# A change to a kernel

A Trainium2 kernel in raw Bass. Each change is traced through the code before it is run; then its result is given, and at the end why.

## The inputs

From the reference program:

~~~python
D_MODEL = 1024
BATCH = 1
SEQ = 2048
DEPTH = 1
CHUNK = 64
D_MIX = D_MODEL
HEAD_DIM = 64
D_ATTN = D_MIX // 2
N_Q_HEADS = D_ATTN // HEAD_DIM
N_KV_HEADS = 2
Q_PER_KV = N_Q_HEADS // N_KV_HEADS
WINDOW = 128
WINDOW_CHUNKS = WINDOW // CHUNK
ROPE_THETA = 500000.0
ROPE_DIM = HEAD_DIM // 4
D_CONV = D_MIX - D_ATTN
CONV_WIDTH = 31
D_FF = 2816
FFN_CONV_WIDTH = 3
LN_EPS = 1e-5
ALPHA = (2.0 * DEPTH) ** 0.25
BETA = (8.0 * DEPTH) ** -0.25
Q_END = N_Q_HEADS * HEAD_DIM
K_END = Q_END + N_KV_HEADS * HEAD_DIM
V_END = K_END + N_KV_HEADS * HEAD_DIM
D_IN = V_END + 2 * D_CONV
MAX_POS_OFFSET = 100000
kernel_name = "hymba_conformer_swa_sink_convffn_deepnorm"
_drawn_inputs = setup_inputs
def setup_inputs(seed: int = 0) -> dict:
    key = jax.random.key(seed)
    ks = jax.random.split(key, 20)
    f32 = jnp.float32
    L = DEPTH
    def nrm(k, shape, scale):
        return jax.random.normal(k, shape, f32) * scale
    x = jax.random.normal(ks[0], (BATCH, SEQ, D_MODEL), f32)
    offsets = jax.random.randint(ks[1], (BATCH, 1), 0, MAX_POS_OFFSET, dtype=jnp.int32)
    positions = offsets + jnp.arange(SEQ, dtype=jnp.int32)[None, :]
    in_ln_g = 1.0 + nrm(ks[2], (D_MODEL,), 0.02)
    in_ln_b = nrm(ks[3], (D_MODEL,), 0.02)
    col_scale = jnp.concatenate([jnp.ones((K_END,), f32),
                                 jnp.full((V_END - K_END,), BETA, f32),
                                 jnp.ones((D_IN - V_END,), f32)])
    w_in = nrm(ks[4], (L, D_MODEL, D_IN), D_MODEL ** -0.5) * col_scale
    sinks = nrm(ks[5], (L, N_Q_HEADS), 0.5)
    conv_w = nrm(ks[6], (L, CONV_WIDTH, D_CONV), CONV_WIDTH ** -0.5)
    conv_b = nrm(ks[7], (L, D_CONV), 0.02)
    conv_ln_g = 1.0 + nrm(ks[8], (L, D_CONV), 0.02)
    conv_ln_b = nrm(ks[9], (L, D_CONV), 0.02)
    w_o = nrm(ks[10], (L, D_MIX, D_MODEL), BETA * D_MIX ** -0.5)
    ln1_g = 1.0 + nrm(ks[11], (L, D_MODEL), 0.02)
    ln1_b = nrm(ks[12], (L, D_MODEL), 0.02)
    w_up = nrm(ks[13], (L, D_MODEL, 2 * D_FF), D_MODEL ** -0.5)
    ffn_conv_w = nrm(ks[14], (L, FFN_CONV_WIDTH, 2 * D_FF), FFN_CONV_WIDTH ** -0.5)
    ffn_conv_b = nrm(ks[15], (L, 2 * D_FF), 0.02)
    w_down = nrm(ks[16], (L, D_FF, D_MODEL), BETA * D_FF ** -0.5)
    ln2_g = 1.0 + nrm(ks[17], (L, D_MODEL), 0.02)
    ln2_b = nrm(ks[18], (L, D_MODEL), 0.02)
    return {"x": x, "positions": positions, "in_ln_g": in_ln_g, "in_ln_b": in_ln_b,
            "w_in": w_in, "sinks": sinks, "conv_w": conv_w, "conv_b": conv_b,
            "conv_ln_g": conv_ln_g, "conv_ln_b": conv_ln_b, "w_o": w_o,
            "ln1_g": ln1_g, "ln1_b": ln1_b, "w_up": w_up, "ffn_conv_w": ffn_conv_w,
            "ffn_conv_b": ffn_conv_b, "w_down": w_down, "ln2_g": ln2_g, "ln2_b": ln2_b}
def setup_inputs(seed=0):
    import zlib
    import numpy as np
    out = dict(_drawn_inputs(seed))
    spreads = {}
    factors = {'in_ln_b': 2.818,
     'sinks': 64.0,
     'conv_b': 6.649,
     'conv_ln_g': 8.0,
     'conv_ln_b': 21.428,
     'ln1_g': 2.698,
     'ln1_b': 2.759,
     'ffn_conv_b': 6.421,
     'ln2_g': 8.2,
     'ln2_b': 8.342}
    for name, (base, spread) in spreads.items():
        noise = np.random.default_rng([zlib.crc32(name.encode()), seed]).standard_normal(out[name].shape)
        drawn = base * np.exp(spread * noise) if base else spread * noise
        out[name] = __import__('jax').numpy.asarray(drawn.astype(out[name].dtype))
    for name, factor in factors.items():
        out[name] = (out[name] * factor).astype(out[name].dtype)
    return out
~~~

## The kernel

This version passes the check below. Parts that the changes do not touch are left out, as marked.

~~~python
from contextlib import ExitStack
import numpy as np
import concourse.bass as bass
from concourse import mybir
F32 = mybir.dt.float32
F32R = mybir.dt.float32r
I32 = mybir.dt.int32
ALU = mybir.AluOpType
ACT = mybir.ActivationFunctionType
AX = mybir.AxisListType
P = 128
SEQ = 2048
D = 1024
# ... lines 14 to 22 left out
FTAPS = 3
EPS = 1e-5
ROT = HEAD // 4
# ... lines 26 to 28 left out
NT = SEQ // P
BLK = 512
NB = SEQ // BLK
RB = BLK // P
CT = DC // P
QT = QKV // P
FT = DFF // P
# ... lines 36 to 57 left out
class Count:
    def __init__(self, sem, eng):
        self.sem, self.eng, self.base, self.n = sem, eng, 0, 0
    def inc(self, ins):
        ins.then_inc(self.sem, 1)
        self.n += 1
        return self.n
    def wait(self, n=None):
        self.eng.wait_ge(self.sem, self.base + (self.n if n is None else n))
def row_to_all(ap):
    return ap.rearrange("(o n) -> o n", o=1).broadcast_to([P, ap.shape[0]])
def refine_rstd(nc, chain, rstd, v, y, t):
    chain.wait()
    chain.inc(nc.vector.tensor_tensor(t, y, y, ALU.mult))
    chain.wait()
    chain.inc(nc.vector.scalar_tensor_tensor(out=t, in0=t, scalar=-0.5, in1=v, op0=ALU.mult, op1=ALU.mult))
    chain.wait()
    chain.inc(nc.vector.scalar_tensor_tensor(out=rstd, in0=t, scalar=1.5, in1=y, op0=ALU.add, op1=ALU.mult))
def phase_project(nc, x, positions, ln_g, ln_b, w_tiles, par, con, h_scr, qkv_scr, conv_scr, trig_scr):
    ctx = ExitStack()
    with ctx:
        def sb(name, shape, dt=F32):
            return ctx.enter_context(nc.sbuf_tensor(name, shape, dt))
        used = []
        def sem(name):
            used.append(ctx.enter_context(nc.semaphore(name)))
            return used[-1]
# ... lines 85 to 98 left out
        g_bc, b_bc = gb[:, 0, :], gb[:, 1, :]
# ... lines 100 to 103 left out
        stat = sb("a_stat", [P, RB, 2, 6])
        mv = sb("a_mv", [P, RB, 2])
        vs = sb("a_vs", [P, 5, RB])
        veps, root, inv, tmp, rstd = (vs[:, k, :] for k in range(5))
# ... lines 108 to 120 left out
        norm_ok, scaled_ok, h_ok = sem("a_norm"), sem("a_scaled"), sem("a_h")
# ... lines 122 to 135 left out
        def _(sp):
# ... lines 137 to 148 left out
            def store(n, r):
                sp.wait_ge(h_ok, RB * n + (r + 1))
                sp.dma_start(h_scr[bass.ds(RB * n + r, 1), :, :].rearrange("o p d -> p (o d)"), hs[r]).then_inc(h_st[r], 16)
# ... lines 152 to 166 left out
        def _(act):
# ... lines 168 to 173 left out
            def norm(n, r):
                act.wait_ge(nmr_ok, n + 1)
                if not (isinstance(n, int) and n == 0):
                    act.wait_ge(h_st[r], n * 16)
                nc.scalar.activation(hs[r], xs[:, r, :], ACT.Identity, bias=nmr[:, r:r + 1],
                                     scale=rstd[:, r:r + 1]).then_inc(norm_ok, 1)
# ... lines 180 to 288 left out
        def _(pool):
            nc.gpsimd.memset(half_pi[:], float(np.pi / 2)).then_inc(half_pi_ok, 1)
            nc.gpsimd.memset(glu[:, 0, 0:HALO], 0.0).then_inc(glu_ok, 1)
            def weights_lo(s, slot):
                pool.wait_ge(whi_ok, s + 1)
                nc.gpsimd.tensor_tensor(w_lo[:, slot, :, :], w_raw[:, slot, :, :], w_hi[:, slot, :, :].bitcast(F32),
                                        ALU.subtract).then_inc(wlo_ok, 1)
            def add_bias(n, r):
                pool.wait_ge(scaled_ok, RB * n + (r + 1))
                nc.gpsimd.tensor_tensor(hs[r], hs[r], b_bc, ALU.add).then_inc(h_ok, 1)
            def gate(e, slot, col):
                pool.wait_ge(mm_free, e + 3)
                v = glu[:, slot, bass.ds(col, BLK)]
                nc.gpsimd.tensor_tensor(v, v, sig[:], ALU.mult).then_inc(glu_ok, 1)
# ... lines 303 to 323 left out
            pool.wait_ge(tp_ok, NT)
            nc.gpsimd.memset(glu[:, 1, 0:HALO], 0.0).then_inc(pad_ok, 1)
            def tap_sums(j, at):
                for i in range(at * ACT_TAPS // 2, (at + 1) * ACT_TAPS // 2):
# ... lines 328 to 334 left out
                    nc.gpsimd.tensor_tensor(p, p, prod[:, i % 2, :], ALU.add).then_inc(part_ok, 1)
# ... lines 336 to 347 left out
        def _(dve):
# ... lines 349 to 355 left out
            def block_stats(n):
                chain.wait()
# ... lines 358 to 360 left out
                chain.wait()
                nc.vector.tensor_scalar(veps, mv[:, :, 1], EPS, None, ALU.add).then_inc(veps_ok, 1)
# ... lines 363 to 366 left out
                chain.wait()
                nc.vector.scalar_tensor_tensor(out=nmr[:], in0=mv[:, :, 0], scalar=-1.0, in1=rstd, op0=ALU.mult,
                                               op1=ALU.mult).then_inc(nmr_ok, 1)
                assert chain.n == STEPS
            def scale(n, r):
                dve.wait_ge(norm_ok, RB * n + (r + 1))
                nc.vector.tensor_tensor(hs[r], hs[r], g_bc, ALU.mult).then_inc(scaled_ok, 1)
            def lo_of(n, r):
                dve.wait_ge(hi_ok, RB * n + (r + 1))
                at = bass.ds((RB * n + r) * P, P)
                nc.vector.tensor_tensor(hT_lo[:, :, at], tp[r % 2], hT_hi[:, :, at].bitcast(F32), ALU.subtract).then_inc(lo_ok, 1)
# ... lines 378 to 404 left out
            seq = Count(ang_seq, dve)
            dve.wait_ge(pos_ld, 16 * (ROT // 2 + 1))
            seq.inc(nc.vector.tensor_copy(ang[:], pos[:]))
            seq.wait()
            seq.inc(nc.vector.tensor_scalar(ang[:], ang[:], freq[:, 0:1], None, ALU.mult))
            seq.wait()
            seq.inc(nc.vector.tensor_scalar(turns[:], ang[:], 1 / TWO_PI, ROUND, ALU.mult, ALU.add))
            seq.wait()
            seq.inc(nc.vector.tensor_scalar(turns[:], turns[:], ROUND, None, ALU.subtract))
            for pi_k in (PI_1, PI_2, PI_3):
                seq.wait()
                seq.inc(nc.vector.scalar_tensor_tensor(out=ang[:], in0=turns[:], scalar=-pi_k, in1=ang[:], op0=ALU.mult, op1=ALU.add))
            seq.wait()
            nc.vector.tensor_scalar(ang[:], ang[:], BELOW_PI, -BELOW_PI, ALU.min, ALU.max).then_inc(ang_ok, 1)
            dve.wait_ge(ang_ok, 1)
            nc.vector.scalar_tensor_tensor(out=turns[:], in0=ang[:], scalar=-1.0, in1=ang[:], op0=ALU.mult, op1=ALU.max).then_inc(ang_ok, 1)
            dve.wait_ge(pad_ok, 1)
            with dve.Fori(0, CT) as j:
# ... lines 423 to 425 left out
                for k in range(ACT_TAPS, TAPS):
# ... lines 427 to 429 left out
                    else:
                        chain.wait()
# ... lines 432 to 434 left out
                chain.wait()
                dve.wait_ge(part_ok, (ACT_TAPS - 1) * NB * (j + 1) + 2)
                dve.wait_ge(conv_free, 16 * (j + 1))
                nc.vector.tensor_tensor(conv_out[:, bass.ds(j % 2, 1), :].rearrange("p o t -> p (o t)"), acc[:], part,
                                        ALU.add).then_inc(conv_ok, 1)
        @block.tensor
        def _(pe):
# ... lines 442 to 470 left out
            pe.wait_ge(lo_ok, NT)
# ... lines 472 to 503 left out
def phase_mix(nc, trig_scr, par, con, w_o, ln_g, ln_b, h_scr, qkv_scr, conv_scr, h1_scr, h1T_scr):
    ctx = ExitStack()
    with ctx:
        def sb(name, shape, dt=F32):
            return ctx.enter_context(nc.sbuf_tensor(name, shape, dt))
        def ps(name, shape):
            return ctx.enter_context(nc.psum_tensor(name, shape, F32))
        def sem(name):
            return ctx.enter_context(nc.semaphore(name))
# ... lines 513 to 520 left out
        g_bc, b_bc = sb("m_g", [P, D]), sb("m_b", [P, D])
# ... lines 522 to 539 left out
        stat, mv = sb("m_stat", [P, 2, 6]), sb("m_mv", [P, 2])
        lv, ly, lt, lr = (sb(f"m_l{k}", [P, 1]) for k in range(4))
# ... lines 542 to 545 left out
        mean = var = aux[:, 0:P]
        vT = tps[:, BLK:BLK + 2 * P].rearrange("p (c k) -> p c k", c=CHUNKS)
        pv = score[0][:, :, :].rearrange("p g k -> p (g k)").rearrange("p (c t q) -> p c t q", c=CHUNKS, t=4)
        con_ld, trig_ld, row_ld = sem("m_con_ld"), sem("m_trig_ld"), sem("m_row_ld")
# ... lines 550 to 564 left out
        resid_ok, lv_ok, ly_ok, norm_ok, scaled_ok, h1_ok, h1T_ok = (sem("m_" + n) for n in ("resid", "lv", "ly", "norm", "scaled", "h1", "h1T"))
        soft_seq, cn_seq, ln_seq, z_seq, lact_seq, cact_seq, stats_seen = (sem("m_" + n) for n in ("soft_seq", "cn_seq", "ln_seq", "z_seq", "lact_seq", "cact_seq", "stats_seen"))
# ... lines 567 to 577 left out
        def _(sp):
            def load_in(x):
# ... lines 580 to 587 left out
                half = ROT // 2
                for g in range(NKV):
                    row = HEAD * g
                    heads = q_rows[4 * HEAD * g:4 * HEAD * (g + 1), x.tokens()].rearrange("(h d) t -> d h t", d=HEAD)
                    for to, of in ((0, half), (half, 0)):
                        sp.dma_start(turned[row + to:row + to + half, x.slot, 0:4, :], heads[of:of + half]).then_inc(turned_ld[x.slot], 16)
                        sp.dma_start(turned[row + to:row + to + half, x.slot, 4, :], qkv_scr[4, row + of:row + of + half, x.tokens()]).then_inc(turned_ld[x.slot], 16)
# ... lines 595 to 626 left out
            sp.dma_start(g_bc[:], row_to_all(ln_g)).then_inc(row_ld, 16)
            sp.dma_start(b_bc[:], row_to_all(ln_b)).then_inc(row_ld, 16)
# ... lines 629 to 637 left out
        def _(pool):
# ... lines 639 to 641 left out
            nc.gpsimd.memset(eps[:], EPS).then_inc(pads_ok, 1)
# ... lines 643 to 647 left out
            def rotate(n):
# ... lines 649 to 651 left out
                nc.gpsimd.tensor_tensor(qk_cos[:, :, :], qk_in[:, n.slot, :, :], each(cos[:, tok], 5), ALU.mult).then_inc(cos_ok, 1)
# ... lines 653 to 656 left out
                nc.gpsimd.tensor_tensor(kr[:, CHUNK:], qk_cos[:, 4, :], qk_sin[:, 4, :], ALU.add).then_inc(kr_ok, 1)
                pool.wait_ge(sin_qk_ok, 2 * n.t + 2)
                view = "p t (c q) -> p c t q"
                nc.gpsimd.tensor_tensor(qr[:, :, :].rearrange("p c (t q) -> p c t q", t=4),
                                        qk_cos[:, 0:4, :].rearrange(view, c=CHUNKS),
                                        qk_sin[:, 0:4, :].rearrange(view, c=CHUNKS), ALU.add).then_inc(qr_ok, 1)
            def affine(p):
                pool.wait_ge(norm_ok, p.t + 1)
                nc.gpsimd.tensor_tensor(r[:, p.slot, :], r[:, p.slot, :], g_bc[:], ALU.mult).then_inc(scaled_ok, 1)
                pool.wait_ge(scaled_ok, p.t + 1)
                nc.gpsimd.tensor_tensor(r[:, p.slot, :], r[:, p.slot, :], b_bc[:], ALU.add).then_inc(h1_ok, 1)
# ... lines 668 to 673 left out
            def first(n):
                rotate(n)
                for k in WO_POOL:
                    pool.wait_ge(wo_hi_ok, k + 1)
                    nc.gpsimd.tensor_tensor(wo_lo[:, k, :], wo_raw[:, k % WO_SLOTS, :], wo_hi[:, k, :].bitcast(F32),
                                            ALU.subtract).then_inc(wo_lo_pool_ok, 1)
                pool.wait_ge(row_ld, 32)
            steps(pool, first, step, lambda p, c: affine(p), affine)
        @block.scalar
        def _(act):
# ... lines 684 to 693 left out
            def square(n):
                act.wait_ge(centre_ok, n.t + 1)
                nc.scalar.activation(squares[:, :, :], cc[:, :, :], ACT.Square).then_inc(square_ok, 1)
# ... lines 697 to 699 left out
            def conv_root(n):
                act.wait_ge(var_ps, n.t + 1)
                nc.scalar.activation(cln[:], var, ACT.Ln, bias=eps[:]).then_inc(cact_seq, 1)
# ... lines 703 to 723 left out
            def row_root(p):
                act.wait_ge(lv_ok, p.t + 1)
                nc.scalar.activation(lt[:], lv[:], ACT.Ln).then_inc(lact_seq, 1)
                act.wait_ge(lact_seq, p.t + 1)
                nc.scalar.activation(ly[:], lt[:], ACT.Exp, scale=-0.5).then_inc(ly_ok, 1)
# ... lines 729 to 732 left out
            def store(p):
                act.wait_ge(h1_ok, p.t + 1)
                act.dma_start(h1_scr[bass.ds(p.t, 1), :, :].rearrange("o p d -> p (o d)"), r[:, p.slot, :]).then_inc(h1_st[p.slot], 16)
                act.wait_ge(h1T_ok, p.t + 2)
                act.dma_start(h1T_scr[:, :, p.tokens()].rearrange("k p t -> p k t"), h1T[:, p.slot, :, :]).then_inc(h1T_st[p.slot], 16)
# ... lines 738 to 765 left out
            def final(p):
# ... lines 767 to 769 left out
                for s in range(2):
                    act.wait_ge(h1_st[s], 16 * (NT // 2 + 1))
                    act.wait_ge(h1T_st[s], 16 * (NT // 2 + 1))
# ... lines 773 to 777 left out
        def _(dve):
            nc.vector.memset(cos[:], 1.0).then_inc(cos_pad, 1)
            dve.wait_ge(trig_ld, 16 * 8)
            for g in range(NKV):
                nc.vector.tensor_scalar(sin[HEAD * g:HEAD * g + ROT // 2, :], sin[HEAD * g:HEAD * g + ROT // 2, :], -1.0, None, ALU.mult).then_inc(minus_ok, 1)
            dve.wait_ge(minus_ok, NKV)
            dve.wait_ge(con_ld, 16 * 5)
            def wo_lo_of(ks):
                for k in ks:
                    dve.wait_ge(wo_hi_ok, k + 1)
                    nc.vector.tensor_tensor(wo_lo[:, k, :], wo_raw[:, k % WO_SLOTS, :], wo_hi[:, k, :].bitcast(F32),
                                            ALU.subtract).then_inc(wo_lo_ok, 1)
            def residual(p):
# ... lines 791 to 794 left out
                nc.vector.scalar_tensor_tensor(out=r[:, p.slot, :], in0=h_in[:, p.slot, :], scalar=ALPHA, in1=y[:],
                                               op0=ALU.mult, op1=ALU.add).then_inc(resid_ok, 1)
            def attn_lo(c):
                dve.wait_ge(attn_hi_ok, c.t + 1)
                view = "p t (c q) -> p c t q"
                nc.vector.tensor_tensor(mix_lo[:, c.slot, 0:4, :].rearrange(view, c=CHUNKS), pv,
                                        mix_hi[:, c.slot, 0:4, :].bitcast(F32).rearrange(view, c=CHUNKS),
                                        ALU.subtract).then_inc(attn_lo_ok, 1)
            def rotate(n):
# ... lines 804 to 806 left out
                nc.vector.tensor_tensor(qk_sin[:, 4, :], turned[:, n.slot, 4, :], sin[:, tok], ALU.mult).then_inc(sin_qk_ok, 1)
                nc.vector.tensor_tensor(qk_sin[:, 0:4, :], turned[:, n.slot, 0:4, :], each(sin[:, tok], 4), ALU.mult).then_inc(sin_qk_ok, 1)
            def centre(n):
                dve.wait_ge(mean_ps, n.t + 1)
                after(dve, cact_seq, 4 * n.t - 2)
                nc.vector.tensor_tensor(cc[:, :, :], conv_in[:, n.slot, :, :], each(mean, CT), ALU.subtract).then_inc(centre_ok, 1)
            def row_stats(p):
                seq = Count(ln_seq, dve)
# ... lines 815 to 818 left out
                seq.wait()
                dve.sem_inc(stats_seen, 1)
                seq.inc(nc.vector.bn_aggr(mv[:], stat[:].rearrange("p a s -> p (a s)")))
                seq.wait()
                nc.vector.tensor_scalar(lv[:], mv[:, 1:2], EPS, None, ALU.add).then_inc(lv_ok, 1)
            def row_norm(p):
                seq = Count(ln_seq, dve)
# ... lines 826 to 828 left out
                seq.wait()
                nc.vector.tensor_scalar(r[:, p.slot, :], r[:, p.slot, :], mv[:, 0:1], lr[:], ALU.subtract, ALU.mult).then_inc(norm_ok, 1)
# ... lines 831 to 833 left out
            def soft_shift(n, g):
# ... lines 835 to 844 left out
                nc.vector.tensor_tensor(prob[:, g, :, KEYS], sink[:, g, :], peak[:, g, :], ALU.subtract).then_inc(soft_seq, 1)
                nc.vector.scalar_tensor_tensor(out=prob[:, g, :, 0:KEYS], in0=score[g][:, :, :], scalar=SCALE,
                                               in1=along(peak[:, g, :], KEYS), op0=ALU.mult, op1=ALU.subtract).then_inc(shift_ok, 1)
            def soft_norm(n, g):
                dve.wait_ge(exp_ok, NKV * n.t + (g + 1))
                nc.vector.tensor_reduce(den[:, g, :], prob[:, g, :, :], AX.X, ALU.add).then_inc(soft_seq, 1)
                dve.wait_ge(soft_seq, n.t * (NKV * 5) + (3 * NKV + 2 * g + 1))
                nc.vector.reciprocal(inv[:, g, :], den[:, g, :]).then_inc(soft_seq, 1)
                dve.wait_ge(soft_seq, n.t * (NKV * 5) + (3 * NKV + 2 * g + 2))
                nc.vector.tensor_tensor(prob[:, g, :, 0:KEYS], prob[:, g, :, 0:KEYS], along(inv[:, g, :], KEYS), ALU.mult).then_inc(prob_ok, 1)
# ... lines 855 to 858 left out
            def conv_norm(n):
                seq = Count(cn_seq, dve)
# ... lines 861 to 864 left out
                seq.wait()
                assert seq.n == 4
                nc.vector.tensor_tensor(cc[:, :, :], cc[:, :, :], each(cr[:], CT), ALU.mult).then_inc(cn_ok, 1)
            def log_gate(n):
                dve.wait_ge(gate_ok, n.t + 1)
                nc.vector.scalar_tensor_tensor(out=ce[:, :, :], in0=cz[:, :, :], scalar=0.0, in1=ce[:, :, :],
                                               op0=ALU.min, op1=ALU.subtract).then_inc(z_seq, 1)
            def swish(n):
                dve.wait_ge(gate_exp_ok, n.t + 1)
                after(dve, conv_lo_ok, n.t)
                nc.vector.tensor_tensor(sw[:, :, :], cz[:, :, :], ce[:, :, :], ALU.mult).then_inc(swish_ok, 1)
            def conv_lo(n):
                dve.wait_ge(conv_hi_ok, n.t + 1)
                nc.vector.tensor_tensor(mix_lo[:, n.slot, 4:8, :], sw[:, :, :], mix_hi[:, n.slot, 4:8, :].bitcast(F32),
                                        ALU.subtract).then_inc(conv_lo_ok, 1)
# ... lines 880 to 918 left out
        def _(pe):
# ... lines 920 to 950 left out
            def project(c, ks):
                for k in ks:
# ... lines 953 to 962 left out
                    for a, w in ((mix_hi, wo_hi), (mix_hi, wo_lo), (mix_lo, wo_hi)):
                        for half in range(2):
                            at = slice(half * BLK, (half + 1) * BLK)
                            m = nc.tensor.matmul(y[:, at], a[:, c.slot, k, :], w[:, k, at],
                                                 start=(k == 0 and w is wo_hi and a is mix_hi),
                                                 stop=(k == KT - 1 and a is mix_lo))
# ... lines 969 to 988 left out
            def step(p, c, n):
                means(n)
                if c is not None:
# ... lines 992 to 994 left out
                if c is not None:
# ... lines 996 to 999 left out
                if c is not None:
                    project(c, (7,))
                values(n)
                if p is not None:
                    h1_transposes(p, NKV * (p.t + 3))
            def last(p, c):
                project(c, range(KT))
                h1_transposes(p, NKV * NT)
# ... lines 1008 to 1014 left out
P1, P5, P6, P4, P7, P2, P3 = range(7)
def phase_up(nc, par, w_tiles, h1T_scr, act_scr):
    ctx = ExitStack()
    with ctx:
        def sb(name, shape, dt=F32):
            return ctx.enter_context(nc.sbuf_tensor(name, shape, dt))
        def sem(name):
            return ctx.enter_context(nc.semaphore(name))
# ... lines 1023 to 1034 left out
        bias = sb("u_bias", [P, 2 * FT])
        mm = [[ctx.enter_context(nc.psum_tensor(f"u_mm{m}{n}", [P, BLK], F32)) for n in range(NB)] for m in range(2)]
# ... lines 1037 to 1046 left out
        block = ctx.enter_context(nc.Block())
# ... lines 1048 to 1056 left out
        def _(sp):
            for q in range(2 * NB):
# ... lines 1059 to 1064 left out
                if q == 1:
                    sp.dma_start(taps[:, :, :], par[:, PAR_FTAPS:PAR_FB].rearrange("p (c t) -> p c t", t=FTAPS)).then_inc(par_ld, 16)
                    sp.dma_start(bias[:], par[:, PAR_FB:PAR_SINK]).then_inc(par_ld, 16)
# ... lines 1068 to 1071 left out
            def store_even(e):
# ... lines 1073 to 1075 left out
                sp.dma_start(to(P7, e), s34[:]).then_inc(s3_st, 16)
            def store_odd(e):
                sp.wait_ge(act_ok, 2 * e + 2)
                sp.dma_start(wide(to(P2, e)), half_of(y[:, 1, :], 0)).then_inc(odd_st, 16)
# ... lines 1080 to 1085 left out
                sp.dma_start(to(P3, e), s34[:]).then_inc(s4_st, 16)
# ... lines 1087 to 1094 left out
            for b in range(2):
                at = slice(b * BLK, (b + 1) * BLK)
                for h, ph in ((0, P2), (1, P4)):
# ... lines 1098 to 1100 left out
                for ph, src, ok, st in ((P5, s1, s1_ok, s1_st), (P6, s2, s2_ok, s2_st), (P3, s34, s4_ok, s4_st)):
# ... lines 1102 to 1109 left out
        def _(pool):
# ... lines 1111 to 1113 left out
            def difference(e):
                pool.wait_ge(act_ok, 2 * e + 1)
                pool.wait_ge(s4_st, 16 * e + 16)
                nc.gpsimd.tensor_tensor(wide(s34[:]), half_of(even[:], 0), half_of(even[:], 1), ALU.subtract).then_inc(s3_ok, 1)
            def sums(e):
                pool.wait_ge(act_ok, 2 * e + 2)
                pool.wait_ge(s1_st, 16 * e + 16)
                nc.gpsimd.tensor_tensor(wide(s1[:]), half_of(even[:], 1), half_of(y[:, 1, :], 1), ALU.add).then_inc(s1_ok, 1)
                pool.wait_ge(s1_ok, e + 1)
                pool.wait_ge(s2_st, 16 * e + 16)
                nc.gpsimd.tensor_tensor(wide(s2[:]), wide(s1[:]), half_of(even[:], 0), ALU.subtract).then_inc(s2_ok, 1)
                pool.wait_ge(s2_ok, e + 1)
                pool.wait_ge(s3_st, 16 * e + 16)
                nc.gpsimd.tensor_tensor(wide(s34[:]), half_of(y[:, 1, :], 0), wide(s2[:]), ALU.subtract).then_inc(s4_ok, 1)
            def last_sums(b):
# ... lines 1129 to 1136 left out
                nc.gpsimd.tensor_tensor(s1[:, at], even[:, hi], y[:, 1, hi], ALU.add).then_inc(s1_ok, 1)
                pool.wait_ge(s1_ok, e + 1 + b)
                nc.gpsimd.tensor_tensor(s2[:, at], s1[:, at], even[:, lo], ALU.subtract).then_inc(s2_ok, 1)
                pool.wait_ge(s2_ok, e + 1 + b)
                nc.gpsimd.tensor_tensor(s34[:, at], y[:, 1, lo], s2[:, at], ALU.subtract).then_inc(s4_ok, 1)
# ... lines 1142 to 1148 left out
        def _(act):
# ... lines 1150 to 1152 left out
            def take(count, m, n):
                act.wait_ge(mm_ok, count + 1)
                nc.scalar.copy(z[:, m, bass.ds(PAD + n * BLK, BLK)], mm[m][n][:]).then_inc(z_ok, 1)
# ... lines 1156 to 1159 left out
            for q in range(2 * NB):
# ... lines 1161 to 1165 left out
                if q % 2 and q > 1:
                    for m in range(2):
                        take(q - 3 + m, m, q // 2 - 1)
            for m in range(2):
                take(2 * NB - 2 + m, m, NB - 1)
                weights_hi(2, m)
            gelu(0)
            def pair(j, last):
                act.wait_ge(conv_ok, 2 * j - 1)
                for n in range(NB):
                    take(products_count(j, 0, n), 0, n)
# ... lines 1177 to 1179 left out
                for n in range(NB):
                    take(products_count(j, 1, n), 1, n)
# ... lines 1182 to 1189 left out
        def _(dve):
            def weights_lo(s, slot):
                dve.wait_ge(whi_ok, s + 1)
                nc.vector.tensor_tensor(w_lo[:, slot, :, :], w_raw[:, slot, :, :], w_hi[:, slot, :, :].bitcast(F32),
                                        ALU.subtract).then_inc(wlo_ok, 1)
            def tap(s, k):
                return taps[:, bass.ds(s, 1), k:k + 1].rearrange("p o t -> p (o t)")
            def convolve(j, m):
                s, steps = 2 * j + m, FTAPS - 1
                dve.wait_ge(z_ok, NB * s + NB)
                nc.vector.tensor_scalar(y[:, m, :], z[:, m, PAD:], tap(s, PAD), bias[:, bass.ds(s, 1)], ALU.mult,
                                        ALU.add).then_inc(conv_seq, 1)
                for k in range(PAD):
                    dve.wait_ge(conv_seq, steps * s + (k + 1))
                    v = nc.vector.scalar_tensor_tensor(out=y[:, m, :], in0=z[:, m, k:k + SEQ], scalar=tap(s, k),
                                                       in1=y[:, m, :], op0=ALU.mult, op1=ALU.add)
                    v.then_inc(conv_seq if k < PAD - 1 else conv_ok, 1)
            def last_value():
                s, base = 2 * FT - 1, (FTAPS - 1) * (2 * FT - 1)
                for n in range(NB):
                    at = slice(n * BLK, (n + 1) * BLK)
                    dve.wait_ge(z_ok, NB * s + n + 1)
                    nc.vector.tensor_scalar(y[:, 1, at], z[:, 1, PAD + n * BLK:PAD + (n + 1) * BLK], tap(s, PAD),
                                            bias[:, s:s + 1], ALU.mult, ALU.add).then_inc(conv_seq, 1)
                    for k in range(PAD):
                        dve.wait_ge(conv_seq, base + (PAD + 1) * n + (k + 1))
                        nc.vector.scalar_tensor_tensor(out=y[:, 1, at], in0=z[:, 1, n * BLK + k:(n + 1) * BLK + k], scalar=tap(s, k),
                                                       in1=y[:, 1, at], op0=ALU.mult, op1=ALU.add).then_inc(conv_seq, 1)
                    dve.wait_ge(conv_seq, base + (PAD + 1) * (n + 1))
                    dve.wait_ge(gelu_ok, FT)
                    nc.vector.tensor_tensor(y[:, 1, at], y[:, 1, at], y[:, 0, at], ALU.mult).then_inc(last_ok, 1)
            def gated(j, out):
                dve.wait_ge(gelu_ok, j + 1)
                dve.wait_ge(conv_ok, 2 * j + 2)
                nc.vector.tensor_tensor(out, y[:, 1, :], y[:, 0, :], ALU.mult).then_inc(act_ok, 1)
            for q in range(2 * NB):
# ... lines 1226 to 1229 left out
                nc.vector.tensor_tensor(hT_lo[:, at, bass.ts(q // 2, BLK)], stage[:, q % 2, :, :],
                                        hT_hi[:, at, bass.ts(q // 2, BLK)].bitcast(F32), ALU.subtract).then_inc(lo_ok, 1)
# ... lines 1232 to 1264 left out
        def _(pe):
            def products(m, n, ks=range(KT)):
                for k in ks:
                    for w, h in ((w_hi, hT_hi), (w_hi, hT_lo), (w_lo, hT_hi)):
                        last = nc.tensor.matmul(mm[m][n][:], w[:, m, k, :], h[:, k, bass.ts(n, BLK)],
                                                start=(k == 0 and w is w_hi and h is hT_hi),
                                                stop=(k == KT - 1 and w is w_lo))
# ... lines 1272 to 1288 left out
def phase_down(nc, w_down, ln_g, ln_b, act_scr, h1_scr, out):
    ctx = ExitStack()
    with ctx:
        def sb(name, shape, dt=F32):
            return ctx.enter_context(nc.sbuf_tensor(name, shape, dt))
        def sem(name):
            return ctx.enter_context(nc.semaphore(name))
        RAW = 5
        PAIRS = NT // 2
        UNITS = 7 * PAIRS
        BANKS = 4
        wd_hi = sb("d_wd_hi", [P, 2, HALF, BLK], F32R)
        wd_lo = sb("d_wd_lo", [P, 2, HALF, BLK], F32R)
        wd_raw = sb("d_wd_raw", [P, RAW, BLK])
        total = sb("d_total", [P, 2, PAIRS, D])
        a_raw = sb("d_a_raw", [P, 2, HALF, P])
        a_hi = sb("d_a_hi", [P, 2, HALF, P], F32R)
# ... lines 1306 to 1314 stand in the diff
        wsum_ok, wfin_ok, whi_ok, wlo_ok = sem("d_wsum"), sem("d_wfin"), sem("d_whi"), sem("d_wlo")
        ahi_ok, alo_ok, y_ok = sem("d_ahi"), sem("d_alo"), sem("d_y_ok")
# ... lines 1317 to 1323 stand in the diff
        def rows(half, i):
            t = (2 * (i // RB) + half) * RB + i % RB
            return slice(t * P, (t + 1) * P)
        def tile_of(half, i):
            return 2 * (i // RB) * RB + half * RB + i % RB
        PIECES = {P1: [(0, 0)], P5: [(0, 1)], P6: [(1, 1)], P4: [(1, 0)], P7: [(1, 1), (0, 1)], P2: [(1, 0)], P3: [(1, 1)]}
        FIRST_PIECE = [HALF * (ph + (ph > P7)) for ph in range(7)]
        def piece(ph, k, which=0):
# ... lines 1332 to 1346 stand in the diff
                ph, i = divmod(u, PAIRS)
                if u > 1:
                    sp.wait_ge(alo_ok, u - 1)
                sp.dma_start(a_raw[:, u % 2, :, :], act_scr[ph, :, :, i * P:(i + 1) * P].rearrange("k p t -> p k t")).then_inc(a_ld[u % 2], 16)
            def load_w(ph, k):
                for which, (odd, half) in enumerate(PIECES[ph]):
                    q = piece(ph, k, which)
                    if q >= RAW:
                        sp.wait_ge(wlo_ok, OWNER[q - RAW] + 1)
                    sp.dma_start(wd_raw[:, q % RAW, :], w_down[2 * k + odd, :, half * BLK:(half + 1) * BLK]).then_inc(wd_ld[q % RAW], 16)
            def load_h1(i, cols, free):
                if free is not None:
                    sp.wait_ge(*free)
                for half in (LO, HI):
                    sp.dma_start(h1[:, half, :], h1_scr[tile_of(half, i), :, cols]).then_inc(h1_ld, 16)
            load_w(P1, 0)
            load_a(0)
            for k in range(1, HALF):
# ... lines 1365 to 1372 stand in the diff
                    load_a(u + 2)
                if ph < P3:
                    for k in SHARE[i]:
# ... lines 1376 to 1383 stand in the diff
                n = HALF * (ph - 1) + k
                q = piece(ph, k)
                t = wd_raw[:, q % RAW, :]
                pool.wait_ge(wd_ld[q % RAW], 16 * (q // RAW + 1))
                if ph == P7:
                    r = piece(ph, k, 1)
                    pool.wait_ge(wd_ld[r % RAW], 16 * (r // RAW + 1))
                    nc.gpsimd.tensor_tensor(t, t, wd_raw[:, r % RAW, :], ALU.subtract).then_inc(wfin_ok, 1)
                    return
                old = (ph - 1) % 2
                pool.wait_ge(wlo_ok, HALF * (ph - 1) + k + 1)
# ... lines 1395 to 1413 stand in the diff
                act.wait_ge(a_ld[u % 2], 16 * (u // 2 + 1))
                if u > 1:
                    act.wait_ge(y_ok, u - 1)
                nc.scalar.copy(a_hi[:, u % 2, :, :], a_raw[:, u % 2, :, :]).then_inc(ahi_ok, 1)
            def weights_hi(ph, k):
                q = piece(ph, k)
                if ph in (P5, P6, P4, P7):
                    act.wait_ge(wfin_ok, HALF * (ph - 1) + k + 1)
                else:
                    act.wait_ge(wd_ld[q % RAW], 16 * (q // RAW + 1))
                if ph > 1:
                    act.wait_ge(y_ok, PAIRS * (ph - 1))
                nc.scalar.copy(wd_hi[:, ph % 2, k, :], wd_raw[:, q % RAW, :]).then_inc(whi_ok, 1)
            def take(u):
                ph, i = divmod(u, PAIRS)
                if ph == P1:
                    act.wait_ge(y_ok, u + 1)
                    nc.scalar.copy(total[:, LO, i, FIRST], y[u % BANKS][:]).then_inc(p1_ok, 1)
# ... lines 1432 to 1437 stand in the diff
            def store(n):
                half, i = LN_ORDER[n]
                act.wait_ge(out_ok, n + 1)
                act.dma_start(out[0, rows(half, i), :], total[:, half, i, :]).then_inc(out_st, 16)
            nc.scalar.preload_act_table(ACT.Sqrt)
            weights_hi(P1, 0)
# ... lines 1444 to 1471 stand in the diff
            def act_lo(u):
                dve.wait_ge(ahi_ok, u + 1)
                nc.vector.tensor_tensor(a_lo[:, u % 2, :, :], a_raw[:, u % 2, :, :], a_hi[:, u % 2, :, :].bitcast(F32),
                                        ALU.subtract).then_inc(alo_ok, 1)
            def weights_lo(ph, k):
                dve.wait_ge(whi_ok, HALF * ph + k + 1)
                nc.vector.tensor_tensor(wd_lo[:, ph % 2, k, :], wd_raw[:, piece(ph, k) % RAW, :],
                                        wd_hi[:, ph % 2, k, :].bitcast(F32), ALU.subtract).then_inc(wlo_ok, 1)
            def take(u):
                ph, i = divmod(u, PAIRS)
                q11, q12 = total[:, LO, i, FIRST], total[:, LO, i, SECOND]
                q21, q22 = total[:, HI, i, FIRST], total[:, HI, i, SECOND]
                ps = y[u % BANKS][:]
                if ph in (P1, P5):
                    return
                dve.wait_ge(y_ok, u + 1)
                if ph == P6:
                    dve.wait_ge(p1_ok, i + 1)
                    nc.vector.tensor_tensor(q21, q11, ps, ALU.add).then_inc(u2_ok, 1)
                    dve.wait_ge(u2_ok, i + 1)
                    dve.wait_ge(p5_ok, i + 1)
                    nc.vector.tensor_tensor(q12, q21, q22, ALU.add).then_inc(u2p5_ok, 1)
                elif ph == P4:
                    dve.wait_ge(u2p5_ok, i + 1)
                    nc.vector.tensor_tensor(q21, q21, ps, ALU.add).then_inc(p4_ok, 1)
                    dve.wait_ge(p4_ok, i + 1)
                    dve.wait_ge(h1_ld, 32 * (i + 1))
                    nc.vector.scalar_tensor_tensor(out=total[:, :, i, FIRST], in0=h1[:], scalar=ALPHA, in1=total[:, :, i, FIRST],
                                                   op0=ALU.mult, op1=ALU.add).then_inc(left_ok, 1)
                elif ph == P7:
# ... lines 1502 to 1561 stand in the diff
                ph, i = divmod(u, PAIRS)
                done = {P1: p1_ok, P5: p5_ok, P6: u2_ok, P4: p4_ok, P7: c22_ok, P2: c11_ok, P3: c12_ok}[ph]
                pe.wait_ge(done, i + 1)
            for u in range(UNITS):
                ph, i = divmod(u, PAIRS)
                pe.wait_ge(alo_ok, u + 1)
                if u >= BANKS:
                    bank_free(u - BANKS)
                for k in range(HALF):
                    if i == 0:
                        pe.wait_ge(wlo_ok, HALF * ph + k + 1)
                    for a, w in ((a_hi, wd_hi), (a_hi, wd_lo), (a_lo, wd_hi)):
                        m = nc.tensor.matmul(y[u % BANKS][:], a[:, u % 2, k, :], w[:, ph % 2, k, :],
                                             start=(k == 0 and a is a_hi and w is wd_hi),
                                             stop=(k == HALF - 1 and a is a_lo))
                m.then_inc(y_ok, 1)
def build(nc, io, out):
    def scratch(name, shape):
        return nc.dram_tensor(name, shape, F32, kind="Internal").ap()
    h, h1 = scratch("h_scr", (NT, P, D)), scratch("h1_scr", (NT, P, D))
# ... lines 1582 to 1588 left out
def lay_out(v):
# ... lines 1590 to 1602 left out
    assert par.shape == (P, PAR_N)
    w_o = a["w_o"][0]
    heads = w_o[:DC].reshape(2, NQ // 2, HEAD, D).transpose(1, 0, 2, 3).reshape(NQ // 2, P, D)
    con = np.zeros((P, CON_N), np.float32)
    con[:, CON_ID:CON_ID + P] = np.eye(P)
    for base in (0, HEAD):
        for i in range(ROT // 2):
            con[base + ROT // 2 + i, CON_ROT + base + i] = -1.0
            con[base + i, CON_ROT + base + ROT // 2 + i] = 1.0
    con[:, CON_FREQ] = np.repeat(ROPE_THETA ** (-np.arange(ROT // 2) / (ROT // 2)), NT)
    con[:, CON_ONES:CON_ONES + P] = 1 / DC
    return {
        "x": a["x"][0], "positions": a["positions"], "in_ln_g": a["in_ln_g"], "in_ln_b": a["in_ln_b"],
        "w_in": columns(a["w_in"][0], IN_TILES), "w_o": np.ascontiguousarray(
            np.concatenate([heads, w_o[DC:].reshape(CT, P, D)]).transpose(1, 0, 2)),
        "w_up": columns(a["w_up"][0], ffn_order), "w_down": a["w_down"][0].reshape(FT, P, D),
# ... lines 1619 to 1621 left out
def kernel(**inputs):
# ... lines 1623 to 1627 left out
    out = nc.dram_tensor("out", (1, SEQ, D), F32, kind="ExternalOutput").ap()
# ... lines 1629 to 1631 left out
~~~

## The check

Each version is built for the chip and then run in the instruction-level simulator with its race detector on. The run must end, and the outputs must be finite and agree with the reference within bounds. A version can fail by a data race, a semaphore race, a deadlock, NaN or inf, wrong values, a read of memory that it has not written, or a refusal by the build. The simulator fills memory that was never written with NaN and refuses most reads of bytes that still belong to an earlier tile.

## Change 1, to the kernel above

~~~diff
--- before.py
+++ after.py
@@ -1306,9 +1306,11 @@
         a_lo = sb("d_a_lo", [P, 2, HALF, P], F32R)
         h1 = sb("d_h1", [P, 2, BLK])
         g_bc, b_bc = sb("d_g", [P, D]), sb("d_b", [P, D])
-        stat, mv = sb("d_stat", [P, 2, 6]), sb("d_mv", [P, 2])
-        lv, ls, ly, lt, lr = (sb(f"d_l{k}", [P, 1]) for k in range(5))
+        row_sum, minus_mean, squares_sum = (sb("d_" + n, [P, 1]) for n in ("row_sum", "minus_mean", "squares_sum"))
+        lv, ls, ly, lt = (sb(f"d_l{k}", [P, 1]) for k in range(4))
+        lr = sb("d_lr", [P, 2])
         y = [ctx.enter_context(nc.psum_tensor(f"d_y{s}", [P, BLK], F32)) for s in range(BANKS)]
+        unused = ctx.enter_context(nc.psum_tensor("d_unused", [P, D], F32))
         wd_ld = [sem(f"d_wd_ld{s}") for s in range(RAW)]
         a_ld = [sem(f"d_a_ld{s}") for s in range(2)]
         h1_ld, row_ld, out_st = sem("d_h1_ld"), sem("d_row_ld"), sem("d_out_st")
@@ -1317,7 +1319,7 @@
         p1_ok, p5_ok, u2_ok, u2p5_ok, p4_ok = sem("d_p1"), sem("d_p5"), sem("d_u2"), sem("d_u2p5"), sem("d_p4")
         left_ok, right_ok = sem("d_left"), sem("d_right")
         c21_ok, c22_ok, c11_ok, c12_ok = sem("d_c21"), sem("d_c22"), sem("d_c11"), sem("d_c12")
-        ln_seq, lv_ok, ls_ok, norm_ok, scaled_ok, out_ok = (sem("d_" + n) for n in ("ln_seq", "lv", "ls", "norm", "scaled", "out"))
+        ln_seq, sum_ok, mean_ok, ssq_ok, lv_ok, ls_ok, gain_ok, out_ok = (sem("d_" + n) for n in ("ln_seq", "sum", "mean", "ssq", "lv", "ls", "gain", "out"))
         block = ctx.enter_context(nc.Block())
         LO, HI = 0, 1
         FIRST, SECOND = slice(0, BLK), slice(BLK, D)
@@ -1332,15 +1334,10 @@
             return FIRST_PIECE[ph] + len(PIECES[ph]) * k + which
         OWNER = [HALF * ph + k for ph in range(7) for k in range(HALF) for _ in PIECES[ph]]
         SHARE = ((0, 1), (2, 3), (4, 5), (6, 7), (8,), (9,), (10,), ())
-        NORM_HI = {(P2, 2): 0, (P2, 4): 1, (P2, 5): 2, (P2, 6): 3, (P2, 7): 4, (P3, 0): 5, (P3, 2): 6, (P3, 4): 7}
-        LN_ORDER = []
-        for ph in (P2, P3):
-            for i in range(PAIRS):
-                if (ph, i) in NORM_HI:
-                    LN_ORDER.append((HI, NORM_HI[ph, i]))
-                if ph == P3 and i:
-                    LN_ORDER.append((LO, i - 1))
-        LN_ORDER.append((LO, PAIRS - 1))
+        LN_ORDER = [(HI, i) for i in range(PAIRS)] + [(LO, i) for i in range(PAIRS)]
+        def norm_at(u):
+            n = u - PAIRS * P2 - 1
+            return n if 0 <= n else None
         @block.sync
         def _(sp):
             def load_a(u):
@@ -1365,8 +1362,6 @@
                 load_w(P1, k)
                 if k == 4:
                     load_a(1)
-            sp.dma_start(g_bc[:], row_to_all(ln_g)).then_inc(row_ld, 16)
-            sp.dma_start(b_bc[:], row_to_all(ln_b)).then_inc(row_ld, 16)
             for u in range(UNITS):
                 ph, i = divmod(u, PAIRS)
                 if u + 2 < UNITS:
@@ -1376,8 +1371,11 @@
                         load_w(ph + 1, k)
                 if ph == P4:
                     load_h1(i, FIRST, (left_ok, i) if i else None)
-                if ph == P2:
+                if ph == P7:
                     load_h1(i, SECOND, (right_ok, i) if i else (left_ok, PAIRS))
+                if u == PAIRS * P7:
+                    sp.dma_start(g_bc[:], row_to_all(ln_g)).then_inc(row_ld, 16)
+                    sp.dma_start(b_bc[:], row_to_all(ln_b)).then_inc(row_ld, 16)
         @block.gpsimd
         def _(pool):
             def weight_sum(ph, k):
@@ -1395,19 +1393,9 @@
                 nc.gpsimd.tensor_tensor(t, t, wd_hi[:, old, k, :].bitcast(F32), ALU.subtract).then_inc(wsum_ok, 1)
                 pool.wait_ge(wsum_ok, n + 1)
                 nc.gpsimd.tensor_tensor(t, t, wd_lo[:, old, k, :].bitcast(F32), ALU.subtract).then_inc(wfin_ok, 1)
-            def affine(n):
-                half, i = LN_ORDER[n]
-                r = total[:, half, i, :]
-                pool.wait_ge(norm_ok, n + 1)
-                nc.gpsimd.tensor_tensor(r, r, g_bc[:], ALU.mult).then_inc(scaled_ok, 1)
-                pool.wait_ge(scaled_ok, n + 1)
-                nc.gpsimd.tensor_tensor(r, r, b_bc[:], ALU.add).then_inc(out_ok, 1)
             for ph in (P5, P6, P4, P7):
                 for k in range(HALF):
                     weight_sum(ph, k)
-            pool.wait_ge(row_ld, 32)
-            for n in range(NT):
-                affine(n)
         @block.scalar
         def _(act):
             def act_hi(u):
@@ -1432,6 +1420,25 @@
                 if ph == P5:
                     act.wait_ge(y_ok, u + 1)
                     nc.scalar.copy(total[:, HI, i, SECOND], y[u % BANKS][:]).then_inc(p5_ok, 1)
+            def row_of(n):
+                half, i = LN_ORDER[n]
+                return total[:, half, i, :]
+            def row_sums(n):
+                half, i = LN_ORDER[n]
+                act.wait_ge(right_ok if half == HI else c12_ok, i + 1)
+                if half == HI:
+                    act.wait_ge(c21_ok, i + 1)
+                else:
+                    act.wait_ge(c11_ok, i + 1)
+                if n:
+                    act.wait_ge(mean_ok, n)
+                nc.scalar.activation(unused[:], row_of(n), ACT.Identity, accum_out=row_sum[:]).then_inc(sum_ok, 1)
+            def row_squares(n):
+                act.wait_ge(mean_ok, n + 1)
+                if n:
+                    act.wait_ge(lv_ok, n)
+                act.wait_ge(sum_ok, n + 1)
+                nc.scalar.activation(unused[:], row_of(n), ACT.Square, bias=minus_mean[:], accum_out=squares_sum[:]).then_inc(ssq_ok, 1)
             def root(n):
                 act.wait_ge(lv_ok, n + 1)
                 nc.scalar.activation(ls[:], lv[:], ACT.Sqrt).then_inc(ls_ok, 1)
@@ -1444,28 +1451,28 @@
             act_hi(0)
             for k in range(1, HALF):
                 weights_hi(P1, k)
-            n = 0
             for u in range(UNITS):
                 ph, i = divmod(u, PAIRS)
+                n = norm_at(u)
                 if u + 1 < UNITS:
                     act_hi(u + 1)
                 if u:
                     take(u - 1)
+                if n is not None:
+                    row_sums(n)
+                    row_squares(n)
                 if ph < P3:
                     for k in SHARE[i]:
                         weights_hi(ph + 1, k)
-                if (ph, i) in NORM_HI:
+                if n is not None:
                     root(n)
-                    if n:
-                        store(n - 1)
-                    n += 1
-                if ph == P3 and i:
-                    root(n)
-                    store(n - 1)
-                    n += 1
-            root(n)
-            store(n - 1)
-            store(n)
+                if n is not None and n > 1:
+                    store(n - 2)
+            row_sums(NT - 1)
+            row_squares(NT - 1)
+            root(NT - 1)
+            for n in range(NT - 3, NT):
+                store(n)
             act.wait_ge(out_st, 16 * NT)
         @block.vector
         def _(dve):
@@ -1502,60 +1509,69 @@
                     dve.wait_ge(left_ok, i + 1)
                     nc.vector.tensor_tensor(q21, q21, ps, ALU.add).then_inc(c21_ok, 1)
                     nc.vector.tensor_tensor(q22, q12, ps, ALU.add).then_inc(c22_ok, 1)
-                elif ph == P2:
-                    nc.vector.tensor_tensor(q11, q11, ps, ALU.add).then_inc(c11_ok, 1)
                     dve.wait_ge(c22_ok, i + 1)
                     dve.wait_ge(h1_ld, 32 * (PAIRS + i + 1))
                     nc.vector.scalar_tensor_tensor(out=total[:, :, i, SECOND], in0=h1[:], scalar=ALPHA, in1=total[:, :, i, SECOND],
                                                    op0=ALU.mult, op1=ALU.add).then_inc(right_ok, 1)
+                elif ph == P2:
+                    nc.vector.tensor_tensor(q11, q11, ps, ALU.add).then_inc(c11_ok, 1)
                 else:
                     dve.wait_ge(right_ok, i + 1)
                     nc.vector.tensor_tensor(q12, q12, ps, ALU.add).then_inc(c12_ok, 1)
-            def norm(n):
+            def row_mean(n):
+                dve.wait_ge(sum_ok, n + 1)
+                if n:
+                    dve.wait_ge(ssq_ok, n)
+                nc.vector.tensor_scalar(minus_mean[:], row_sum[:], -1.0 / D, None, ALU.mult).then_inc(mean_ok, 1)
+            def row_rstd(n):
+                seq = Count(ln_seq, dve)
+                seq.base = n * 4
+                dve.wait_ge(ssq_ok, n + 1)
+                nc.vector.tensor_scalar(lv[:], squares_sum[:], 1.0 / D, EPS, ALU.mult, ALU.add).then_inc(lv_ok, 1)
+                dve.wait_ge(ls_ok, n + 1)
+                seq.inc(nc.vector.reciprocal(ly[:], ls[:]))
+                refine_rstd(nc, seq, lr[:, n % 2:n % 2 + 1], lv[:], ly[:], lt[:])
+                seq.wait()
+                assert seq.n == 4
+            def row_gain(n):
                 half, i = LN_ORDER[n]
                 r = total[:, half, i, :]
-                seq = Count(ln_seq, dve)
-                seq.base = n * 7
-                if half == HI:
-                    dve.wait_ge(c21_ok, i + 1)
-                    dve.wait_ge(right_ok, i + 1)
-                else:
-                    dve.wait_ge(c11_ok, i + 1)
-                    dve.wait_ge(c12_ok, i + 1)
-                for a in range(2):
-                    seq.inc(nc.vector.bn_stats(stat[:, a, :], r[:, a * BLK:(a + 1) * BLK]))
-                seq.wait()
-                seq.inc(nc.vector.bn_aggr(mv[:], stat[:].rearrange("p a s -> p (a s)")))
-                seq.wait()
-                nc.vector.tensor_scalar(lv[:], mv[:, 1:2], EPS, None, ALU.add).then_inc(lv_ok, 1)
-                dve.wait_ge(ls_ok, n + 1)
-                seq.inc(nc.vector.reciprocal(ly[:], ls[:]))
-                refine_rstd(nc, seq, lr[:], lv[:], ly[:], lt[:])
-                seq.wait()
-                assert seq.n == 7
-                nc.vector.tensor_scalar(r, r, mv[:, 0:1], lr[:], ALU.subtract, ALU.mult).then_inc(norm_ok, 1)
+                nc.vector.scalar_tensor_tensor(out=r, in0=r, scalar=minus_mean[:], in1=g_bc[:], op0=ALU.add, op1=ALU.mult).then_inc(gain_ok, 1)
+            def row_out(n):
+                half, i = LN_ORDER[n]
+                r = total[:, half, i, :]
+                dve.wait_ge(gain_ok, n + 1)
+                nc.vector.scalar_tensor_tensor(out=r, in0=r, scalar=lr[:, n % 2:n % 2 + 1], in1=b_bc[:], op0=ALU.mult, op1=ALU.add).then_inc(out_ok, 1)
             for k in range(HALF):
                 weights_lo(P1, k)
                 if k == 0:
                     act_lo(0)
-            n = 0
             for u in range(UNITS):
                 ph, i = divmod(u, PAIRS)
+                n = norm_at(u)
+                if u:
+                    take(u - 1)
+                if n is not None:
+                    if n:
+                        row_out(n - 1)
+                    else:
+                        dve.wait_ge(row_ld, 32)
+                    row_mean(n)
                 if u + 1 < UNITS:
                     act_lo(u + 1)
-                if u:
-                    take(u - 1)
                 if ph < P3:
                     for k in SHARE[i]:
                         weights_lo(ph + 1, k)
-                if (ph, i) in NORM_HI:
-                    norm(n)
-                    n += 1
-                if ph == P3 and i:
-                    norm(n)
-                    n += 1
+                if n is not None:
+                    row_rstd(n)
+                    dve.wait_ge(ssq_ok, n + 1)
+                    row_gain(n)
             take(UNITS - 1)
-            norm(n)
+            row_out(NT - 2)
+            row_mean(NT - 1)
+            row_rstd(NT - 1)
+            row_gain(NT - 1)
+            row_out(NT - 1)
         @block.tensor
         def _(pe):
             def bank_free(u):
~~~

### Trace

1. Inventory, in diff order.
 - Buffers: `stat`, `mv` and the old `lr` go. New are `row_sum`, `minus_mean`, `squares_sum` `[P, 1]`, `lr` `[P, 2]` and PSUM `unused` `[P, D]`.
 - Semaphores: `norm_ok`, `scaled_ok` go; `sum_ok`, `mean_ok`, `ssq_ok`, `gain_ok` come.
 - `LN_ORDER` becomes HI 0..7 then LO 0..7, with `norm_at(u)`.
 - SP: the gain and bias loads move to u = 32; the SECOND half of `h1` loads in P7.
 - Pool: `affine` and its waits go.
 - ACT: `row_sums`, `row_squares`, new loop and tail.
 - DVE: the `right_ok` step moves from P2 to P7; `take` moves before `act_lo`; `norm` becomes `row_mean`, `row_rstd`, `row_gain`, `row_out`.

2. Index ranges. `P1, P5, P6, P4, P7, P2, P3 = range(7)`, so P7 = 4, P2 = 5, P3 = 6; PAIRS = 8, UNITS = 56. `norm_at(u)` is u - 41: u = 41 gives n = 0, u = 49 gives n = 8 (LO 0), u = 55 gives n = 14 (LO 6). n = 15 runs after the loop. Stores: n = 2..14 store rows 0..12, then `range(NT - 3, NT)` stores 13, 14, 15. That is 16 stores, matching `out_st, 16 * NT`.

3. Space. HALF is in unseen lines; FT = 22 gives 11. Bytes per partition: `wd_hi` and `wd_lo` 45056 each, `wd_raw` 10240, `total` 65536, three `a_*` 33792, `h1` 4096, `g_bc` and `b_bc` 8192. The sum is 211968. Small tensors were 48 + 8 + 20 = 76 and are now 12 + 16 + 8 = 36. Against about 208 KiB the total is 212004. With 32-byte rounding the small ones are 256 both before and after. It fits. PSUM: 4 banks for `y` plus 2 for `unused` is 6 of 8.

4. Is the ACT write to `unused` legal? It is fp32 and 1024 long over two banks. The Trainium skill's PSUM page lets ScalarE write PSUM with 4-byte dtypes, and its single-bank rule is for a matmul. No matmul and no VectorE instruction touches those banks in this phase, so no engine pair meets there. `accum_out` is fp32 in SBUF, the accumulator output that the ScalarE page describes.

5. Does the early `right_ok` keep the arithmetic? In P7, `q22 = q12 + ps` increments `c22_ok`; then `dve.wait_ge(c22_ok, i + 1)` precedes the in-place step on `total[:, :, i, SECOND]`. Both HI and LO SECOND gain ALPHA·h1 once. P3 later adds to `q12` after `dve.wait_ge(right_ok, i + 1)`. Each element's additions keep their order, so the value is the same. P2 touches only `q11`, whose `left_ok` step was already waited on by DVE in P7.

6. `h1` reuse and SP progress. P4 loads with `(left_ok, i)`; at u = 32 SP waits `left_ok` 8, which comes from `take(31)` at DVE trip 32. That take needs `h1_ld` 256, issued by SP at u = 31. At u = 33, SP waits `right_ok` 1 from `take(32)` at DVE trip 33, needing `h1_ld` 32·9, issued at SP u = 32. Before blocking at u = 32, SP has issued `load_a(34)` and `load_w(P2, 0..1)`, which ACT and DVE trip 32 need. P2's first piece is q = 66; the owner of q - 5 = 61 is P7, k = 8, freed at DVE trip 28. At u = 34, q = 71 needs P2 k = 0, done at DVE trip 32. No cycle. The last, `load_h1(7, SECOND)` at u = 39, waits `right_ok` 7 from DVE trip 39.

7. Can `take(u - 1)` before `act_lo(u + 1)` stall? `take(u - 1)` needs `y_ok` u. PE unit u - 1 needs `alo_ok` u, made by `act_lo(u - 1)` at DVE trip u - 2, and weights from the phase before. Both precede. The slot rewritten by `act_lo(u + 1)` was read by PE unit u - 1; `act_hi(u + 1)` waits `y_ok` u, which covers it.

8. ACT against DVE at n = 0 (u = 41). ACT: `act_hi(42)`, then `row_sums(0)` waits `right_ok` 1 and `c21_ok` 1, long met; `sum_ok` 1. DVE: `take(40)`, `row_ld` 32, `row_mean(0)` on `sum_ok` 1 gives `mean_ok` 1. ACT `row_squares(0)` gives `ssq_ok` 1, then `weights_hi`. DVE: `act_lo(42)`, `weights_lo`, `row_rstd` gives `lv_ok` 1; ACT `root` gives `ls_ok` 1; DVE refines and issues `row_gain`. The two orders interleave without a cycle.

9. Trip n = 8 (u = 49). `row_sums(8)` waits `c12_ok` 1 and `c11_ok` 1. `c12_ok` 1 is from `take(48)`, first in DVE trip 49 and before `row_mean(8)`. ACT ran `act_hi(50)` earlier, so DVE's later `act_lo(50)` is served. `store(6)` waits `out_ok` 7, from `row_out(6)` in DVE trip 48.

10. Tail: DVE runs `take(55)`, `row_out(14)`, `row_mean(15)`; ACT's `row_sums(15)` waits `c12_ok` 8 and `mean_ok` 15. `row_gain(15)` has no explicit `ssq_ok` wait of its own there, but `row_rstd(15)` waited `ssq_ok` 16.

11. Statistic hazards, buffer by buffer.
 - `row_sum`: overwritten after `mean_ok` n, its reader's increment.
 - `minus_mean`: `row_mean(n)` waits `ssq_ok` n for ACT's read; DVE's own read in `row_gain(n - 1)` is finished by `gain_ok` n in `row_out(n - 1)`. DVE writes it and later reads it in `row_gain`: ACT waited `mean_ok` n + 1 before `ssq_ok` n + 1, which DVE waits on, so the same-engine read-after-write the Trainium skill's VectorE page warns of is fenced.
 - `squares_sum`: `row_squares(n)` waits `lv_ok` n.
 - `unused`: `row_squares` waits `sum_ok` n + 1; the next `row_sums` follows `root(n)`, which waited `lv_ok` n + 1, itself after `ssq_ok` n + 1.

12. `lv`, `ls`, `lr`. `lv(n)` is written after `ls_ok` n was seen. `root(n)` overwrites `ls` after `lv_ok` n + 1, issued after the previous `seq.wait()`. Counts: one reciprocal plus three in `refine_rstd` is 4, matching `seq.base = n * 4` and the assert. Suspicion: does `lr[:, n % 2]` get rewritten under `row_out(n - 2)`? That read sits one DVE trip earlier; VectorE's queue is strict FIFO, and DVE has since waited on `mean_ok`-dependent `ssq_ok` and on chain counts of later DVE instructions. Its write reaches `row_out(n)` through the final `seq.wait()`.

13. `total` rows. `row_gain` rewrites the row after `ssq_ok` n + 1, so both ACT reads are over and ACT's `right_ok` and `c*` waits cover the producers. `row_out` waits `gain_ok`; `store` waits `out_ok`. No later take writes HI rows: P2 and P3 write `q11` and `q12`, both LO.

14. Values. `minus_mean` = -sum/D; `lv` = sum((r + minus_mean)²)/D + EPS; output is (r + minus_mean)·g·rstd + b. This is the same layer norm. `g_bc` and `b_bc` are loaded whole before `row_ld` 32, the only gate now, sitting before the first `row_gain`. Pool's removed waits guarded only its own `affine`.

15. Weighing. No fault has turned up. The riskiest new accesses are the double-buffered `lr` and the twice-written `unused`; `act.wait_ge(sum_ok, n + 1)` and the `lv_ok` wait in `root` close the latter. What remains is the builder's handling of `accum_out`. The forecast is a pass.

Verdict before the run: it passes the check (chance of passing: 87 in 100).

### Result

The version passed the check. It also gave the right result on a Trainium2 chip.

## Why change 1 passed

A near version deadlocked:

~~~text
DeadlockException: Deadlock detected!
simulate(): machine quiescent with 5 timeline(s) still parked — deadlock:
  The program has branches, so an instruction said to be still to come may never run.
  Core 0: ACT is stuck at I-9218 (UnconditionalBranch, just after kernel.py:1448): d_out_st (Sem250) is 240 and must be >= 256. Everything found on this core that adds to it has run; ACT I-6432 (DMACopy, kernel.py:1448) is the last in program order.
  Core 0: SP is stuck at I-9228 (EventSemaphore, just after kernel.py:1347): barrier_Pool_Activation_PE_DVE_SP_release (Sem97) is 0 and must be >= 1. PL I-9231 (EventSemaphore) would add 4, but comes 1 instruction after I-9230, where PL is stuck.
[cut]
~~~

From that version to this one:

~~~diff
--- before.py
+++ after.py
@@ -1472,5 +1472,5 @@
             row_squares(NT - 1)
             root(NT - 1)
-            for n in range(NT - 2, NT):
+            for n in range(NT - 3, NT):
                 store(n)
             act.wait_ge(out_st, 16 * NT)
~~~

The place where it could most easily break is the tail of the ACT queue. `act.wait_ge(out_st, 16 * NT)` asks for 256, so all 16 rows must be stored, each adding 16. With `n = u - PAIRS * P2 - 1`, the loop runs rows n = 0 (u = 41) to n = 14 (u = 55). Its `store(n - 2)` under `n > 1` issues 0 to 12, which is 13 stores. Row 15 is computed after the loop. `for n in range(NT - 3, NT):` therefore has to add 13, 14 and 15, and 13 + 3 = 16.

The near version differs only there. `range(NT - 2, NT)` issues 14 and 15, so row 13 is never stored and 15 × 16 = 240. Its message says so: "d_out_st (Sem250) is 240 and must be >= 256", with every adder found having run. SP at the barrier release is a consequence: ACT never arrives.

The rule comes from the code and the message: the increments issued must reach the final wait's value. The other new orderings are held by printed waits, among them `row_mean` on `ssq_ok`, `row_squares` on `sum_ok` and `lv_ok`, and `row_out` on `gain_ok`.

The trace in hindsight. The forecast was right. Step 2 decided it: it counted stores 0 to 12 in the loop and 13, 14, 15 in the tail, "16 stores, matching `out_st, 16 * NT`", which is exactly the count the near version misses by one. Step 15 ranked `lr` and `unused` above that count as riskiest, but both close as traced.

One clause of step 6 is inexact: trip 32 runs `act_hi(33)` and `act_lo(33)`, so it needs `load_w(P2, 0..1)`, while `load_a(34)` serves trip 33; the finding of no cycle stands. Step 3 took HALF as 11 from a left-out definition; the printed `SHARE`, listing k = 0 to 10, agrees. Step 12's argument for reusing an `lr` column rests on DVE queue order and later waits, not on a wait on `out_ok`. The result, under the race detector and on the chip, settles that doubt and step 15's doubt about `accum_out`.

To carry over. When a software-pipelined loop's store lags its compute by more trips than before, count the stores issued in the loop and in the tail, and check that, where nothing else adds to the semaphore, their total increments equal the value of the final completion wait.
